# A change to a kernel

A Trainium2 kernel in raw Bass. Each change is traced through the code before it is run; then its result is given, and at the end why.

## The inputs

From the reference program:

~~~python
D_MODEL = 2048
BATCH = 1
SEQ = 256
DEPTH = 1
D_RNN = 2048
RNN_HEADS = 16
RNN_BLOCK = D_RNN // RNN_HEADS
CONV_WIDTH = 4
LRU_C = 8.0
MLA_HEADS = 16
Q_LORA = 512
KV_LORA = 512
QK_NOPE = 128
QK_ROPE = 64
V_HEAD = 128
ROPE_THETA = 10000.0
Q_BLOCK = 128
PEER_HEADS = 8
N_KEYS = 128
N_EXPERTS = N_KEYS * N_KEYS
D_KEY = 256
PEER_TOPK = 16
PEER_CHUNK = 128
DN_ALPHA = (2.0 * DEPTH) ** 0.25
DN_BETA = (8.0 * DEPTH) ** -0.25
LN_EPS = 1e-5
RMS_EPS = 1e-6
IN_WIDTHS = (D_RNN, D_RNN, Q_LORA, KV_LORA, QK_ROPE, D_MODEL, D_MODEL)
IN_COLS = sum(IN_WIDTHS)
IN_SPLITS = tuple(int(v) for v in np.cumsum(IN_WIDTHS)[:-1])
kernel_name = "hybrid_rglru_mla_peer_deepnorm_adaln"
~~~

The reference program's inputs, by name, type and shape:

~~~text
x: float32 [1, 256, 2048]
c: float32 [1, 2048]
positions: int32 [1, 256]
w_ada: float32 [1, 2048, 12288]
b_ada: float32 [1, 12288]
w_in: float32 [1, 2048, 9280]
conv_w: float32 [1, 4, 2048]
conv_b: float32 [1, 2048]
w_rg_a: float32 [1, 16, 128, 128]
b_rg_a: float32 [1, 2048]
w_rg_x: float32 [1, 16, 128, 128]
b_rg_x: float32 [1, 2048]
rg_lambda: float32 [1, 2048]
w_rnn_out: float32 [1, 2048, 2048]
q_norm_g: float32 [1, 512]
w_uq: float32 [1, 512, 3072]
kv_norm_g: float32 [1, 512]
w_ukv: float32 [1, 512, 4096]
w_mla_out: float32 [1, 2048, 2048]
w_o: float32 [1, 2048, 2048]
ln1_g: float32 [1, 2048]
ln1_b: float32 [1, 2048]
peer_wq: float32 [1, 2048, 2048]
peer_keys: float32 [1, 2, 128, 128]
peer_u: float32 [1, 16384, 2048]
peer_v: float32 [1, 16384, 2048]
ln2_g: float32 [1, 2048]
ln2_b: float32 [1, 2048]
~~~

## The kernel

This version passes the check below. Parts that the changes do not touch are left out, as marked.

~~~python
import math
from contextlib import ExitStack
import numpy as np
import concourse.bass as bass
from concourse import mybir
F32 = mybir.dt.float32
F32R = mybir.dt.float32r
U32 = mybir.dt.uint32
I32 = mybir.dt.int32
ALU = mybir.AluOpType
ACT = mybir.ActivationFunctionType
AX_X = mybir.AxisListType.X
P = 128
D = 2048
S = 256
NT = S // P
KT = D // P
# ... lines 18 to 28 left out
C_XR, C_GR, C_QC, C_KVC = 0, D, 2 * D, 2 * D + RANK
C_KR = C_KVC + RANK
C_GRNN = C_KR + ROPE
C_GMLA = C_GRNN + D
NORM_ROWS = ("ln1_g", "ln1_b", "ln2_b", "ln2_g")
UNIT = 2048
# ... lines 35 to 40 stand in the diff
FRONT, ARENA = 20480, 32520
K_ID, K_MASK, K_ROT, K_IOTA, K_INVF, K_ONES, K_END = 0, 128, 512, 640, 656, 657, 785
def constants():
    c = np.zeros((P, K_END), np.float32)
# ... lines 45 to 60 left out
def unit_rows(w, cols, width=512):
    v = w.reshape(4, 4, P, w.shape[1])
    u = np.stack([v[:, :, :, c:c + width] for c in cols])
    return np.ascontiguousarray(u.transpose(0, 1, 3, 2, 4)).reshape(len(cols) * 4 * P, 4 * width)
def columns_of(*vectors):
# ... lines 66 to 72 stand in the diff
    gates = np.stack([a[n][0].reshape(4, 4, P, P) for n in ("w_rg_a", "w_rg_x")])
    wide = range(0, D, 512)
    out = {
        "x": a["x"], "xT": a["x"][0].T.reshape(KT, P, S).transpose(1, 0, 2).reshape(P, KT * S),
        "par": columns_of(a["conv_w"], a["conv_b"], a["b_rg_a"], a["b_rg_x"], a["rg_lambda"], a["c"], a["q_norm_g"], a["kv_norm_g"], a["b_ada"]),
        "ln1_c": columns_of(a["ln1_g"], a["ln1_b"]), "positions": a["positions"], "w_ada": a["w_ada"],
        "ada_first": first.reshape(ADA_UNITS * P, UNIT),
        "w_in_u": unit_rows(w_in, IN_COLS), "w_gr_u": unit_rows(w_in, (C_GR, C_GR + 256), 256),
        "w_kr": np.concatenate([kr, kr], axis=2).reshape(P, KT * 2 * ROPE),
        "w_uqr": uq[:, :, :, NOPE:].transpose(1, 0, 2, 3).reshape(P, LT * HEADS * ROPE),
        "w_uq_h": uq[:, :, :, :NOPE].transpose(2, 1, 0, 3).reshape(HEADS * P, LT * NOPE),
        "w_ukv_h": ukv.transpose(2, 1, 0, 3).reshape(HEADS * P, LT * (NOPE + VH)),
        "w_rg": gates.transpose(1, 0, 3, 2, 4).reshape(4 * 2 * P, 4 * P),
        "keysT": a["peer_keys"][0].transpose(2, 0, 1).reshape(P, 2 * NK),
# ... lines 87 to 93 left out
class Chain:
    def __init__(self, eng, sem):
        self.eng, self.sem, self.base, self.n = eng, sem, 0, 0
    def do(self, ins):
        ins.then_inc(self.sem, 1)
        self.n += 1
        return ins
    def wait(self):
        self.eng.wait_ge(self.sem, self.base + self.n)
    def enter(self, i, first, per):
        self.kept, self.per = self.base + self.n, per
        self.base, self.n = i * per + (self.kept - first * per), 0
# ... lines 106 to 108 left out
def build(nc, t, out):
    with ExitStack() as ctx:
        def sem(name):
            return ctx.enter_context(nc.semaphore(name))
        with nc.sbuf_tensor("front", [P, FRONT], F32) as front, nc.sbuf_tensor("arena", [P, ARENA], F32) as arena:
            pass
        split = {n: ctx.enter_context(nc.sbuf_tensor(f"split_{n}", [P, words], F32R)) for n, words in (
            ("ring", RING * UNIT), ("f0", 2 * D), ("between0", 2 * D), ("pada", 2 * D), ("ht", KT * S), ("w0", 4096), ("w1", 4096), ("between1", 2048),
            ("hg", KT * S), ("g0", KT * S), ("between2", KT * S), ("ot", KT * S))}
        ps = ctx.enter_context(nc.psum_tensor("ps", [P, 8, 512], F32))
        R_RING, R_MODS, R_PADA = 0, 8192, 16384
        R_HT, R_WORK, R_HG, R_G, R_OT, R_SM = 0, 4096, 14336, 18432, 26624, 30720
        def at(off, n):
            return arena[:, off:off + n]
# ... lines 123 to 127 left out
        def small(n):
            sm[0] += n
            assert sm[0] <= ARENA
            return sm[0] - n
        ring = [infront(R_RING + UNIT * s, UNIT) for s in range(RING)]
        ring3 = [r.rearrange("p (t c) -> p t c", t=4) for r in ring]
# ... lines 134 to 140 stand in the diff
        cst = at(small(K_END), K_END)
        ident = cst[:, K_ID:K_ID + P]
        ones = cst[:, K_ONES:K_ONES + P]
        o_par = small(P + 24 + 6 * KT)
        colA = at(o_par, P)
        colB = at(o_par + P, 24)
        o_mod = o_par + P + 24
        modc = at(o_mod, 6 * KT)
# ... lines 149 to 156 stand in the diff
        snm = at(small(2), 2)
        ssum = at(small(2), 2)
        srec = at(small(2), 2)
        o_bn = [small(24) for _ in range(NT)]
        bn6 = [at3(o, 4, 6) for o in o_bn]
        mv2, rstd2 = (at3(small(2 * NT), NT, 2) for _ in range(2))
        shift2 = at(small(NT), NT)
        mv, rstd, shift = ([v[:, T, :] for T in range(NT)] for v in (mv2, rstd2, shift2.unsqueeze(2)))
        zraw = at(small(8), 8)
        zu = at(small(8), 8)
        zg = at(small(8), 8)
        zs = at(small(8), 8)
        idxu, idxv = (at(small(8), 8).bitcast(U32) for _ in range(2))
        o_gate = small(NT * EXPERTS)
        o_idx = small(NT * EXPERTS)
# ... lines 172 to 175 left out
        uqr = at3(R_G, LT, HEADS * ROPE)
        o_qr, o_qrs = R_G + 4096, R_G + 6144
# ... lines 178 to 190 left out
        half_flat = [infront(R_MODS + 3 * D + 1024 * i, 1024) for i in range(2)]
        half_w = [w.rearrange("p (t c) -> p t c", t=4) for w in half_flat]
        ada_acc = at(W + 9216, 1024)
        ada_raw = [at(o, 1024) for o in (R_G + 6144, R_G + 7168, R_G + 2048)]
# ... lines 195 to 199 left out
        wg_flat = [at(R_G + 3072 + 512 * k, 512) for k in range(2)]
        wg = at(R_G + 3072, 1024).rearrange("p (g h c) -> p g h c", g=2, h=4)
        def quad(off, j):
            return infront(off + S * j, S)
        x1 = [at(W + D * i, D) for i in range(NT)]
        h2 = [at(W + 2 * D + D * i, D) for i in range(NT)]
# ... lines 206 to 216 left out
        S_HT, S_HG, S_OT, S_MIX = (
            (split[h][:, :], split[l][:, :], off) for h, l, off in (
                ("f0", "ht", R_HT), ("w1", "hg", R_HG), ("ht", "ot", R_OT), ("w1", "g0", R_G)))
# ... lines 220 to 224 left out
        def by_tile(part):
            return part.rearrange("p (k s) -> p k s", k=KT)
        whi = [split["pada"][:, UNIT * i:UNIT * (i + 1)] for i in range(2)]
        wlo = [split["ring"][:, UNIT * i:UNIT * (i + 1)] for i in range(RING)]
        reused = [pada[1], mods[0], at(R_G, D), at(R_G + D, D)]
        wslot = ring + [pada[0]] + reused + [at(R_G + 3 * D, D), mods[3]] + reused + [pada[0]]
# ... lines 231 to 233 left out
        ln1 = [at(R_HG, D), at(R_HG + D, D)]
        ln2 = [at(R_G + 2 * D, D), at(R_OT, D)]
        ln_t = at(R_OT + D, D)
        norm_rows = arena[0:4, R_G + 2 * D:R_G + 3 * D]
        zeros = colA
        zeros4 = zeros.unsqueeze(1).to_broadcast([P, 4, P])
        qT = [at3(R_G + KT * S + 1024 * i, 4, S) for i in range(2)]
        uslot = [at(R_HG, D), at(R_HG + D, D), mods[1], mods[2]] + ring
        vslot = [at(R_G + 3 * D, D)] + reused + [pada[0], at(R_HT, D), at(R_HT + D, D)]
# ... lines 243 to 248 stand in the diff
        rows_need, rows_ok, ln2_rows_ok = (sem(n) for n in ("rows_need", "rows_ok", "ln2_rows_ok"))
        in_ln_cols = sem("in_ln_cols")
# ... lines 251 to 257 stand in the diff
        in_u = [sem(f"in_u{i}") for i in range(8)]
        in_v = [sem(f"in_v{i}") for i in range(8)]
        dve_s, act_s, pool_s = sem("dve_self"), sem("act_self"), sem("pool_self")
        rope_ok = sem("rope_ok")
        pool_gate, dve_gate = sem("pool_gate"), sem("dve_gate")
        ada_used = sem("ada_used")
        sigc_ok, y_need, y_ok = (sem(n) for n in ("sigc_ok", "y_need", "y_ok"))
        r_ok, sin_ok = sem("angles_ok"), sem("sin_ok")
        acc_ok, modc_done, hT_ok = (sem(n) for n in ("acc_ok", "modc_done", "hT_ok"))
        unit_used, out_act, out_dve = (sem(n) for n in ("unit_used", "out_act", "out_dve"))
# ... lines 268 to 283 left out
        ada_v = t["w_ada"][0].rearrange("(t p) c -> p t c", p=P)
        block = ctx.enter_context(nc.Block())
        def psblock(b):
            return ps[:, 2 * (b % 2):2 * (b % 2) + 2, :]
# ... lines 288 to 323 stand in the diff
                b = h % 2
                sp.dma_start(uq_flat[b], t["w_uq_h"][h * P:(h + 1) * P, :]).then_inc(in_head[b], 16)
                sp.dma_start(ukv_flat[b], t["w_ukv_h"][h * P:(h + 1) * P, :]).then_inc(in_head[b], 16)
# ... lines 327 to 329 left out
            def unit_load(b, s):
                sp.wait_ge(unit_used, 4 * b + s - 3)
                sp.dma_start(ring[s], input_unit(b, s)).then_inc(in_ring[s], 16)
# ... lines 333 to 335 left out
            for s in range(RING):
# ... lines 337 to 350 left out
            for b in range(B_XR + 3 + HEADS // 2, B_RNN):
                for s in range(RING):
                    unit_load(b, s)
            with sp.Fori(0, 4) as g:
                units("w_rnn_out_u", g, g + B_RNN)
            sp.dma_start(at(W + 8448, 2 * NK), t["keysT"]).then_inc(in_keys, 16)
            with sp.Fori(0, 2) as g:
                units("w_mla_out_u", g, g + B_MLA)
            sp.wait_ge(mod_used, 8 * KT)
            sp.dma_start(at3(W, NT, D), t["x"][0].rearrange("(t p) c -> p t c", p=P)).then_inc(in_x2, 16)
            sp.dma_start(ln_cols, t["ln1_c"]).then_inc(in_ln_cols, 16)
            with sp.Fori(2, 4) as g:
                units("w_mla_out_u", g, g + B_MLA)
            sp.wait_ge(unit_used, 4 * (B_RNN + 4))
            for i, n in enumerate(("ln1_g", "ln1_b")):
                sp.dma_start(ln1[i], bass.AP(t[n].tensor, t[n].offset, [[0, P], [1, D]])).then_inc(in_ln1, 16)
            with sp.Fori(0, 4) as g:
                units("w_o_u", g, g + B_O)
            def query_weights(u, landed):
# ... lines 370 to 376 stand in the diff
                query_weights(s, in_ring[s])
            for u in (4, 5, 7, 8):
                query_weights(u, in_wq[u])
            sp.wait_ge(out_dve, 14)
            query_weights(6, in_wq[6])
            sp.wait_ge(unit_used, 4 * B_WQ + 5)
            query_weights(15, in_wq[15])
            for s in range(RING):
                sp.wait_ge(unit_used, 4 * B_WQ + s + 6)
# ... lines 386 to 395 left out
        def _(pool):
            me = Chain(pool, pool_s)
            pool.wait_ge(rope_ok, 1)
            for i in range(4 * KT):
                if i >= 3:
                    pool.wait_ge(mod_used, i - 2)
                pool.dma_start(ada_raw[i % 3], ada_v[:, i % KT:i % KT + 1, 2 * D + 1024 * (i // KT):2 * D + 1024 * (i // KT + 1)].rearrange("p t c -> p (t c)")
                               ).then_inc(in_ada[i % 3], 16)
            def ada_load(n, kt):
                pool.wait_ge(mod_used, n * KT + (4 * KT + kt - 3))
                pool.dma_start(ada_raw2[kt % 4], ada_v[:, kt:kt + 1, bass.ds(n * 1024 + 4 * D, 1024)].rearrange("p t c -> p (t c)")
                               ).then_inc(in_ada2[kt % 4], 16)
            pool.wait_ge(h_oout, HEADS)
            with pool.Fori(0, 4) as n:
                for kt in range(KT):
                    ada_load(n, kt)
            for e in range(TOPK):
# ... lines 413 to 419 left out
                elif s >= 4:
                    pool.wait_ge(unit_used, 4 * B_WQ + s - 3)
                pool.indirect_dma_start(uslot[s], None, t["peer_u"][0], bass.IndirectOffsetOnAxis(arena[:, o_idx + e:o_idx + e + 1].bitcast(U32), 0)
                                        ).then_inc(in_u[s], 16)
            def index_group(ix, H, e):
                pool.sem_inc(pool_gate, 1)
                me.do(pool.tensor_copy(ix[:, e % 8:e % 8 + GROUP], arena[:, bass.ds(H * TOPK + (o_idx + e), GROUP)].bitcast(U32)))
                me.wait()
                pool.sem_inc(pool_gate, 1)
            def u_group(H, ahead, q):
# ... lines 430 to 434 left out
                for s in range(e % 8, e % 8 + GROUP):
                    pool.indirect_dma_start(uslot[s], None, t["peer_u"][0], bass.IndirectOffsetOnAxis(idxu[:, s:s + 1], 0)).then_inc(in_u[s], 16)
            def v_group(H, q):
# ... lines 438 to 440 left out
                for s in range(e % 8, e % 8 + GROUP):
                    pool.indirect_dma_start(vslot[s], None, t["peer_v"][0], bass.IndirectOffsetOnAxis(idxv[:, s:s + 1], 0)).then_inc(in_v[s], 16)
            def first_v(s):
                pool.wait_ge(unit_used, 4 * B_WQ + (10, 12, 13, 14, 15, 16, 16, 16)[s])
# ... lines 445 to 458 left out
            with pool.Fori(1, last - 2) as H:
# ... lines 460 to 482 left out
            def one(table, e, slots, landed):
                o, s = o_idx + last * TOPK + e, e % 8
                pool.indirect_dma_start(slots[s], None, t[table][0], bass.IndirectOffsetOnAxis(arena[:, o:o + 1].bitcast(U32), 0)).then_inc(landed[s], 16)
# ... lines 486 to 493 left out
        def _(pe):
            def mm(o, l, r, start, stop, **k):
                return pe.matmul(o, l, r, start=start, stop=stop, skip_group_check=True, **k)
            pe.wait_ge(in_cst, 16)
            def unit(b, s):
                o = psblock(b).rearrange("p b (h c) -> p (b h) c", h=2)
                pe.wait_ge(in_ring[s], 16 * (b + SLOT_BASE))
                w = ring[s][:, 0:1024].rearrange("p (t c) -> p t c", t=4)
                for k in range(4):
                    kt = 4 * s + k
                    for m in (2, 3):
# ... lines 505 to 546 stand in the diff
                pe.wait_ge(sq_ok, i + 1)
                for k in range(LT):
                    last = mm(ps[:, 6 + i, 0:S], ones, sq2[i][:, k, :], k == 0, k == LT - 1)
                last.then_inc(ssq_done, 1)
# ... lines 551 to 555 left out
            for g in range(4):
                if g == 1:
                    pe.wait_ge(std_ok, 2)
                for a in range(2):
                    for k in range(LT):
                        last = mm(ps[:, 4 + g, a * S:(a + 1) * S], uqr[:, k, (2 * g + a) * P:(2 * g + a + 1) * P], qcT[:, k, :], k == 0, k == LT - 1)
                last.then_inc(q_done, 1)
            unit(B_XR + 1, 1)
            for g in range(4):
                pe.wait_ge(q_out, g + 1)
                mm(ps[:, 4 + g, :], cst[:, K_ROT:K_ROT + P], at(o_qr + 512 * g, 512), True, True).then_inc(q_rot, 1)
            unit(B_XR + 1, 2)
            unit(B_XR + 1, 3)
            pe.wait_ge(q_rotout, 4)
# ... lines 570 to 576 stand in the diff
                    mm(ps[:, 4, 0:S], uq[b][:, k, 0:NOPE], qcT[:, k, :], k == 0, k == LT - 1)
                for k in range(LT):
                    last = mm(ps[:, 4, S:2 * S], ukv[b][:, k, 0:NOPE], kvT[:, k, :], k == 0, k == LT - 1)
                last.then_inc(h_qk, 1)
# ... lines 581 to 584 left out
                for T in range(NT):
                    for k in range(LT):
                        last = mm(ps[:, 7, T * P:(T + 1) * P], kvT[:, k, T * P:(T + 1) * P], ukv[b][:, k, NOPE:], k == 0, k == LT - 1)
# ... lines 588 to 595 left out
            def scores_of(h):
# ... lines 597 to 604 left out
                for T in range(NT):
                    o = ps[:, 5, T * P:(2 * T + 1) * P]
                    n = (T + 1) * P
                    mm(o, qn[:, T * P:(T + 1) * P], kn[:, 0:n], True, False)
                    last = mm(o, qro[half, T * P:(T + 1) * P], krT[half, 0:n], False, True)
                last.then_inc(h_s, 1)
            def values(h):
                pe.wait_ge(h_tout, h + 1)
                pe.wait_ge(h_vout, min(h + 2, HEADS))
                mm(ps[:, 7, S:S + P], vv[h % 2][:, 0, :], pT[:, 0, :], True, True)
                mm(ps[:, 7, S + P:2 * S], vv[h % 2][:, 0, :], pT[:, 1, :], True, False)
                mm(ps[:, 7, S + P:2 * S], vv[h % 2][:, 1, :], pT[:, 2, :], False, True).then_inc(h_o, 1)
            def gate(g, k):
# ... lines 618 to 623 left out
                for m in range(4):
                    last = mm(ps[:, 2 + m // 2, (m % 2) * S:(m % 2 + 1) * S], wg[:, k, m, :], quad(XC, m), True, True)
                last.then_inc(gates_done, 1)
            def mod_columns(src, part):
                for k in range(8):
                    last = mm(ps[:, 4, 8 * part + k:8 * part + k + 1], src[:, k * P:(k + 1) * P], ones[:, 0:1], True, True)
                last.then_inc(modc_done, 1)
            def head_unit(b, s):
# ... lines 632 to 650 left out
                last.then_inc(unit_used, 1)
# ... lines 652 to 678 left out
            def split_blocks(b0, src, evac, ready, first=0, rounds=2, between=None, behind=None):
                hi, lo = by_tile(src[0]), by_tile(src[1])
                with pe.Fori(first, rounds) as g:
                    for k2 in range(2):
# ... lines 683 to 686 left out
                        for s in range(RING):
# ... lines 688 to 691 left out
                            for k in range(4):
                                kt = 4 * s + k
                                start, end = kt == 0, kt == KT - 1
# ... lines 695 to 699 left out
                            last.then_inc(unit_used, 1)
# ... lines 701 to 714 left out
            def branch_blocks(first, rounds, between=None):
                split_blocks(B_G2, S_HT, lambda g, k: pe.wait_ge(out_act, g * 2 + (B_G2 + k - 1)),
                             first=first, rounds=rounds, between=between, ready=lambda s: pe.wait_ge(slo_ok, s + 1))
            def attended_blocks(first, rounds, behind):
                split_blocks(B_MLA, S_OT, lambda g, k: pe.wait_ge(out_dve, g * 2 + (5 + k)),
                             first=first, rounds=rounds, ready=lambda s: pe.wait_ge(slo_ok, 12), behind=behind)
            def output_blocks(first, rounds, behind=None):
                split_blocks(B_O, S_MIX, lambda g, k: pe.wait_ge(out_dve, g * 2 + (9 + k)),
                             first=first, rounds=rounds, ready=lambda s: pe.wait_ge(slo_ok, 12 + s + 1), behind=behind)
# ... lines 724 to 769 left out
            def query_unit(u, half=(0, 1, 2, 3), depth=(0, 1, 2, 3)):
# ... lines 771 to 776 left out
                else:
                    pe.wait_ge(in_ring[s], 16 * (B_WQ + SLOT_BASE))
# ... lines 779 to 804 left out
            for s in range(RING):
                pe.wait_ge(*((in_ring[s], 16 * (B_WQ + SLOT_BASE))))
# ... lines 807 to 819 left out
            query_unit(0, (2, 3)).then_inc(unit_used, 1)
            for s in range(1, RING):
                query_unit(s, (2, 3)).then_inc(unit_used, 1)
            for b in range(1, 4):
                pe.wait_ge(*((stage_ok, 1) if b == 1 else (out_act, B_RNN + b)))
                for s in range(RING):
                    query_unit(RING * b + s).then_inc(unit_used, 1)
# ... lines 827 to 830 left out
            def products(H, T, count=TOPK, end=False):
                for e in range(count):
# ... lines 833 to 835 left out
                    for j in range(4):
                        last = mm(ps[:, 4 * T + j, :], diag[q], vslot[q][:, j * 512:(j + 1) * 512], False, end and e == TOPK - 1)
                    last.then_inc(pv_done, 1)
            def last_products(H, T, count):
                pe.wait_ge(diag_ok, H * TOPK + TOPK)
                for e in range(TOPK - count, TOPK):
                    pe.wait_ge(in_v[e % 8], H * 32 + 32)
                for j in range(4):
                    for e in range(TOPK - count, TOPK):
                        last = mm(ps[:, 4 * T + j, :], diag[e % 8], vslot[e % 8][:, j * 512:(j + 1) * 512], False, e == TOPK - 1)
                    last.then_inc(y_done, 1)
            def row_broadcast(n):
                pe.wait_ge(in_rows, 64)
                pe.wait_ge(*((ln2_rows_ok, 1) if n == 3 else (rows_need, n + 1)))
                for j in range(4):
                    last = mm(ps[:, j, :], ident[0:4, n:n + 1].to_broadcast([4, P]), norm_rows[:, j * 512:(j + 1) * 512], True, True)
                last.then_inc(rows_ok, 1)
            pe.wait_ge(zero_ok, 1)
            for T in range(NT):
                pe.wait_ge(*((out_act, B_RNN + 5) if T == 0 else (mod_ok, 4)))
                for j in range(4):
                    mm(ps[:, 4 * T + j, :], zeros, zeros4, True, False)
# ... lines 858 to 865 left out
                with pe.Fori(1 if T == 0 else PH + 4, (T + 1) * PH - 1) as H:
                    products(H, T)
                if T == 0:
                    products(PH - 1, T, end=True)
                    pe.wait_ge(pv_done, 2 * GROUP + EXPERTS)
                    pe.sem_inc(y_done, 4)
                else:
                    products(NT * PH - 1, T, count=TOPK - 2)
                    last_products(NT * PH - 1, T, 2)
        @block.scalar
        def _(act):
            me = Chain(act, act_s)
            A = act.activation
            act.dma_start(cst, t["cst"]).then_inc(in_cst, 16)
            pos = t["positions"]
# ... lines 881 to 891 stand in the diff
            latent(B_QC, W, 6)
            latent(B_KVC, W + 1024, 2)
            act.wait_ge(kr_done, 1)
            A(krraw, ps[:, 4, 0:S], ACT.Copy).then_inc(kr_out, 1)
            def channels_out(b, off, func=ACT.Copy):
# ... lines 897 to 903 stand in the diff
                A(rs2[i], ps[:, 6 + i, 0:S], ACT.Sqrt, bias=eps_rms, scale=1.0 / RANK).then_inc(std_ok, 1)
            act.wait_ge(hT_ok, KT)
            A(S_HT[0], at(S_HT[2], KT * S), ACT.Copy).then_inc(shi_ok, 1)
# ... lines 907 to 909 left out
            def head_weight(i):
                b, s = B_SPLIT + i // RING, i % RING
                act.wait_ge(in_ring[s], 16 * (b + SLOT_BASE))
                if i == 0:
                    act.wait_ge(q_done, 4)
                else:
                    act.wait_ge(unit_used, 4 * b + s - 1 if i > 1 else 4 * B_XR + 5)
# ... lines 917 to 921 left out
                A(wh[0], ring[s][:, 0:1024], ACT.Copy)
                A(wh[1], ring[s][:, 1024:2048], ACT.Copy).then_inc(whi_ok, 1)
            head_weight(0)
            head_weight(1)
            act.wait_ge(unit_used, 4 * (B_XR + 2))
# ... lines 927 to 941 left out
            def recurrence(g):
# ... lines 943 to 948 left out
                for m in range(4):
                    last = A(quad(TP, m), quad(RR, m), ACT.Tanh, scale=sp4[:, 4 * g + m:4 * g + m + 1])
                last.then_inc(tanh_ok, 1)
                act.wait_ge(gelu_in, g + 1)
                A(at(GT, 1024), at(GT, 1024), ACT.Sigmoid, scale=GELU_S).then_inc(gelu_ok, 1)
                act.wait_ge(tanh_ok, g + 1)
                A(infront(TP, 1024), infront(TP, 1024), ACT.Sqrt).then_inc(sqrt_ok, 1)
                if g == 3:
                    act.wait_ge(unit_used, 4 * B_SPLIT + 26)
# ... lines 958 to 960 left out
            for h in range(HEADS):
# ... lines 962 to 982 left out
                A(sc[:, P:3 * P], sc[:, P:3 * P], ACT.Exp, bias=snm[:, 1:2], scale=SM_SCALE, accum_out=ssum[:, 1:2]).then_inc(h_exp, 1)
# ... lines 984 to 994 left out
            def weight(g, b, s):
                act.wait_ge(in_ring[s], g * 32 + 16 * (b + SLOT_BASE))
                act.wait_ge(unit_used, g * 8 + (4 * b + s - 1))
                A(whi[s % 2], ring[s], ACT.Copy).then_inc(whi_ok, 1)
# ... lines 999 to 1013 left out
            def branch_gate(g, b):
                k = b % 2
                act.wait_ge(unit_used, g * 8 + 4 * (b + 1))
# ... lines 1017 to 1051 left out
            def norm(T, c, n):
                act.wait_ge(shift_ok, n)
                x = x1[T][:, 512 * c:512 * (c + 1)]
                A(x, x, ACT.Identity, bias=shift[T], scale=rstd[T][:, 1:2]).then_inc(norm_ok, 1)
# ... lines 1056 to 1061 left out
            def stage_scores(H, ahead):
                A(stage, arena[:, bass.ds(H * (2 * NK) + (R_OT + ahead * 2 * NK), 2 * NK)], ACT.Copy).then_inc(stage_ok, 1)
            def gate_exp(H, ahead):
                act.wait_ge(best_ok, H + (ahead + 1))
                A(gexp, best, ACT.Exp, bias=negbest, accum_out=gsum).then_inc(gexp_ok, 1)
            def query(b):
                k = b % 2
                act.wait_ge(unit_used, 4 * (B_WQ + b + 1))
                if b >= 2:
                    act.wait_ge(sc_done, b - 1)
                A(at(R_G + KT * S + 1024 * k, 1024), ps[:, 2 * k:2 * k + 2, :].rearrange("p b c -> p (b c)"), ACT.Copy).then_inc(out_act, 1)
            def scores_out(b):
                act.wait_ge(sc_done, b + 1)
                for T in range(NT):
                    A(at(R_OT + D * T + 512 * b, 512), ps[:, 4 + 2 * (b % 2) + T, :], ACT.Copy).then_inc(sc_out, 1)
# ... lines 1077 to 1084 left out
            def diagonals(H, q):
                act.wait_ge(a_ok, H * (TOPK // GROUP) + (q + 3))
                for i in range(GROUP):
                    e = q * GROUP + i
                    act.wait_ge(pv_done, H * TOPK + (e + 1))
                    A(diag[e % 8], ident, ACT.Copy, scale=arena[:, bass.ds(H * TOPK + (o_gate + e), 1)]).then_inc(diag_ok, 1)
# ... lines 1091 to 1106 left out
            act.wait_ge(unit_used, 4 * (B_WQ + 1))
            A(at(R_G + KT * S + 512, 512), ps[:, 1, :], ACT.Copy).then_inc(out_act, 1)
# ... lines 1109 to 1183 left out
        def _(dve):
# ... lines 1185 to 1195 left out
            def softplus():
                me.do(TS(lt[3], lam_c, -1.0, None, ALU.mult))
                me.wait()
                me.do(TT(lt[0], lt[3], lam_c, ALU.max))
                me.wait()
                dve.sem_inc(y_need, 1)
                dve.wait_ge(y_ok, 1)
                me.do(TS(lt[2], lt[1], 2.0, None, ALU.add))
                me.wait()
                me.do(V.reciprocal(lt[2], lt[2]))
                me.wait()
                me.do(TT(lt[1], lt[1], lt[2], ALU.mult))
                me.wait()
                me.do(TT(lt[2], lt[1], lt[1], ALU.mult))
                me.wait()
                me.do(TS(lt[4], lt[2], 1.0 / 19.0, None, ALU.mult))
                me.wait()
                for k in range(17, 2, -2):
                    me.do(STT(lt[4], lt[4], 1.0 / k, lt[2], ALU.add, ALU.mult))
                    me.wait()
                me.do(STT(lt[4], lt[4], 1.0, lt[1], ALU.add, ALU.mult))
                me.do(TS(lt[3], lt[3], 0.0, 4.0, ALU.max, ALU.mult))
                me.wait()
                me.do(STT(sp4, lt[4], 8.0, lt[3], ALU.mult, ALU.add))
                me.wait()
                me.do(TS(sigc, sp4, -2.0, None, ALU.mult))
                me.wait()
# ... lines 1223 to 1243 left out
                dve.sem_inc(r_ok, 1)
            def sines():
                dve.wait_ge(sin_ok, 2)
                me.do(V.tensor_copy(sinT, pt[3]))
# ... lines 1248 to 1260 stand in the diff
                    else:
                        TS(part, raw, cact[:, 0:1], None, ALU.mult).then_inc(ada_used, 1)
# ... lines 1263 to 1281 stand in the diff
            dve.wait_ge(krot_done, 1)
            me.wait()
            me.do(TT(rt, krraw, cosT, ALU.mult))
# ... lines 1285 to 1364 left out
            def modulate(g, first, last):
                for kt in range(first, last):
                    i = KT * g + kt
                    dve.wait_ge(in_ada[i % 3], 16 * (i // 3 + 1))
                    if kt:
                        dve.wait_ge(mod_used, i)
                        STT(ada_acc, ada_raw[i % 3], cact[:, kt:kt + 1], ada_acc, ALU.mult, ALU.add).then_inc(mod_used, 1)
# ... lines 1372 to 1378 stand in the diff
                o, w = (0, 4096) if j is None else (1024 * j, 1024)
                dve.wait_ge(shi_ok, n)
                TT(src[1][:, o:o + w], at(src[2] + o, w), src[0][:, o:o + w].bitcast(F32), ALU.subtract).then_inc(slo_ok, 4 if j is None else 1)
            def low_channels(j):
                dve.wait_ge(unit_used, 4 * (B_XR + 1) + j + 1)
                low(S_HT, 1, j)
            def head_weight(i):
                s, wh = i % RING, head_high(i)
                dve.wait_ge(whi_ok, i + 1)
                for j in range(2):
                    part = slice(1024 * j, 1024 * (j + 1))
                    last = TT(wlo[s][:, part], ring[s][:, part], wh[j].bitcast(F32), ALU.subtract)
                last.then_inc(wlo_ok, 1)
            def weight(g, b, s):
                dve.wait_ge(whi_ok, g * 8 + (4 * (b - B_SPLIT) + s + 1))
                TT(wlo[s], ring[s], whi[s % 2].bitcast(F32), ALU.subtract).then_inc(wlo_ok, 1)
            def first_weight(s):
                dve.wait_ge(in_ring[s], 16 * (B_G2 + SLOT_BASE))
                V.tensor_copy(whi[s], ring[s]).then_inc(whi_ok, 1)
# ... lines 1398 to 1446 left out
            dve.wait_ge(unit_used, 4 * B_G2)
# ... lines 1448 to 1471 left out
            def chunk_rows(g, i):
                part = front[:, bass.ds(g * 1024 + o_acc2, 1024)]
                for kt in (2 * i, 2 * i + 1):
                    dve.wait_ge(in_ada2[kt % 4], g * 64 + 16 * (kt // 4 + 1))
                    if kt:
                        dve.wait_ge(mod_used, g * KT + (4 * KT + kt))
                        STT(part, ada_raw2[kt % 4], cact[:, kt:kt + 1], part, ALU.mult, ALU.add).then_inc(mod_used, 1)
                    else:
                        TS(part, ada_raw2[0], cact[:, 0:1], None, ALU.mult).then_inc(mod_used, 1)
            last_part = infront(o_acc2 + 3 * 1024, 1024)
            def last_rows(g, i):
                dve.wait_ge(in_ada2[i % 4], g * 32 + (3 * 64 + 16 * (i // 4 + 1)))
                dve.wait_ge(mod_used, g * 8 + (7 * KT + i))
                STT(last_part, ada_raw2[i % 4], cact[:, bass.ds(g * 8 + i, 1)], last_part, ALU.mult, ALU.add).then_inc(mod_used, 1)
# ... lines 1486 to 1495 left out
            def gated(j, g, b):
                k = b % 2
                dve.wait_ge(unit_used, g * 8 + 4 * (b + 1))
# ... lines 1499 to 1519 left out
            def gated_out(g, b):
                k = b % 2
                dve.wait_ge(unit_used, g * 8 + 4 * (b + 1))
# ... lines 1523 to 1578 left out
            dve.wait_ge(unit_used, 4 * B_WQ)
# ... lines 1580 to 1676 left out
            for e in range(TOPK):
# ... lines 1678 to 1680 left out
                dve.wait_ge(in_u[s], 16 * (first_u[:e + 1].count(s)))
# ... lines 1682 to 1774 left out
~~~

## The check

Each version is built for the chip and then run in the instruction-level simulator with its race detector on. The run must end, and the outputs must be finite and agree with the reference within bounds. A version can fail by a data race, a semaphore race, a deadlock, NaN or inf, wrong values, a read of memory that it has not written, or a refusal by the build. The simulator fills memory that was never written with NaN and refuses most reads of bytes that still belong to an earlier tile.

## Change 1, to the kernel above

~~~diff
--- before.py
+++ after.py
@@ -35,6 +35,7 @@
 RING = 4
 B_QC, B_KVC, B_XR, B_G, B_G2, B_RNN, B_MLA, B_O, B_WQ, B_END = 0, 1, 2, 10, 12, 18, 22, 26, 30, 34
 ADA_UNITS = 2 * KT
+CHUNKS = 8
 SLOT_BASE = ADA_UNITS // RING - B_XR
 B_SPLIT = B_XR + 2
 GROUP = 4
@@ -66,7 +67,7 @@
     return np.ascontiguousarray(np.concatenate([np.reshape(v, (-1, P)) for v in vectors]).T)
 def layouts(a):
     w_in, w_ada = a["w_in"][0], a["w_ada"][0]
-    first = w_ada[:, :2 * D].reshape(2, RING, 2, P, 2, 4, 512).transpose(5, 0, 1, 3, 2, 4, 6)
+    first = w_ada[:, :2 * D].reshape(RING, 4, P, 2, CHUNKS, 256).transpose(4, 0, 2, 1, 3, 5)
     uq = a["w_uq"][0].reshape(LT, P, HEADS, NOPE + ROPE)
     ukv = a["w_ukv"][0].reshape(LT, P, HEADS, NOPE + VH)
     kr = w_in[:, C_KR:C_KR + ROPE].reshape(KT, P, ROPE).transpose(1, 0, 2)
@@ -134,7 +135,7 @@
         mods = [infront(R_MODS + D * i, D) for i in range(4)]
         pada = [infront(R_PADA + D * i, D) for i in range(2)]
         hT = at3(R_HT, KT, S)
-        acc = at(R_G + KT * S, 2 * D).rearrange("p (j h c) -> p j h c", j=4, h=2)
+        acc = at(R_G + KT * S, 2 * D).rearrange("p (j h c) -> p j h c", j=CHUNKS, h=2)
         early_flat = [at(R_HG, D), at(R_HG + D, D), mods[0], pada[0], pada[1], mods[1]]
         early_w = [p.rearrange("p (t c) -> p t c", t=4) for p in early_flat]
         eps_rms, eps_ln = at(small(1), 1), at(small(1), 1)
@@ -149,8 +150,8 @@
         conv_c, convb_c, ba_c, bx_c, lam_c = (colA[:, a:b] for a, b in ((0, 64), (64, 80), (80, 96), (96, 112), (112, 128)))
         sigc = at(small(16), 16)
         cact = at(small(16), 16)
-        sh1 = at(small(4), 4)
-        sc1 = at(small(4), 4)
+        sh1 = at(small(2), 2)
+        sc1 = at(small(2), 2)
         sp4 = at(small(16), 16)
         lt = [at(R_WORK + 9856 + 16 * i, 16) for i in range(5)]
         smx = at(small(2), 2)
@@ -243,6 +244,7 @@
         first_u = (0, 1, 2, 3, 4, 5, 6, 7, 0, 1, 2, 3, 4, 5, 6, 7)
         diag = [at(W + 8192 + P * i, P) for i in range(8)]
         in_cst, in_par, in_pos, in_xT, in_kr = (sem(n) for n in ("in_cst", "in_par", "in_pos", "in_xT", "in_kr"))
+        in_xT0 = sem("in_xT0")
         in_ring = [sem(f"in_ring{i}") for i in range(RING)]
         in_head = [sem(f"in_head{i}") for i in range(2)]
         in_wg, in_x2, in_ln1, in_rows, in_keys = (sem(n) for n in ("in_wg", "in_x2", "in_ln1", "in_rows", "in_keys"))
@@ -251,7 +253,7 @@
         in_wq = {u: sem(f"in_wq{u}") for u in (4, 5, 6, 7, 8, 9, 10, 15)}
         half_done, score0_done, half_ok, h2T1_out = (sem(n) for n in ("half_done", "score0_done", "half_ok", "h2T1_out"))
         in_early = [sem(f"in_early{i}") for i in range(6)]
-        halves_used = sem("halves_used")
+        halves_used, early_used = sem("halves_used"), sem("early_used")
         in_ada = [sem(f"in_ada{i}") for i in range(3)]
         in_ada2 = [sem(f"in_ada2_{i}") for i in range(4)]
         mod_used, col_ok = sem("mod_used"), sem("col_ok")
@@ -288,36 +290,41 @@
         @block.sync
         def _(sp):
             sp.dma_start(at(o_par, P + 24 + 6 * KT), t["par"]).then_inc(in_par, 16)
-            def ada(j, i, first):
+            def ada(j):
                 for s in range(RING):
-                    if not first:
-                        sp.wait_ge(ada_used, i * 8 + (16 * j + 2 * (s - 3)))
-                    sp.dma_start(ring[s], t["ada_first"][bass.ds(i * (RING * P) + (8 * j + s) * P, P), :]).then_inc(in_ring[s], 16)
+                    if j:
+                        sp.wait_ge(ada_used, KT * (j - 1) + 4 * (s + 1))
+                    sp.dma_start(ring[s], t["ada_first"][(RING * j + s) * P:(RING * j + s + 1) * P, :]).then_inc(in_ring[s], 16)
             def input_unit(b, s):
                 return t["w_in_u"][(4 * b + s) * P:(4 * b + s + 1) * P, :]
             def half_unit(h, s):
                 return t["w_gr_u"][(4 * h + s) * P:(4 * h + s + 1) * P, :]
-            for j in range(4):
+            for j in range(CHUNKS):
+                u, k = j // 2, j % 2
+                ada(j)
                 if j == 0:
-                    ada(0, 0, True)
-                    sp.dma_start(at(R_HT, KT * S), t["xT"]).then_inc(in_xT, 16)
-                with sp.Fori(1 if j == 0 else 0, 2) as i:
-                    ada(j, i, False)
+                    sp.dma_start(at(R_HT, 2 * S), t["xT"][:, 0:2 * S]).then_inc(in_xT0, 16)
                 for c, b in enumerate((B_QC, B_KVC, B_XR)):
-                    if j >= 2:
-                        sp.wait_ge(unit_used, 3 * j - 5 + c)
-                    sp.dma_start(early_flat[3 * (j % 2) + c], input_unit(b, j)).then_inc(in_early[3 * (j % 2) + c], 16)
-                if j >= 2:
-                    sp.wait_ge(halves_used, j - 1)
-                sp.dma_start(half_flat[j % 2], half_unit(0, j)).then_inc(in_head[j % 2], 16)
+                    if j >= 4:
+                        sp.wait_ge(unit_used if k else early_used, 3 * (u - 2) + c + 1)
+                    i, before = 3 * (u % 2) + c, 2 * (u // 2) + k
+                    if before:
+                        sp.wait_ge(in_early[i], 16 * before)
+                    sp.dma_start(early_flat[i][:, 1024 * k:1024 * (k + 1)], input_unit(b, u)[:, 1024 * k:1024 * (k + 1)]).then_inc(in_early[i], 16)
+                if j >= 4:
+                    sp.wait_ge(halves_used, j - 3)
+                if before:
+                    sp.wait_ge(in_head[u % 2], 16 * before)
+                sp.dma_start(half_flat[u % 2][:, 512 * k:512 * (k + 1)], half_unit(0, u)[:, 512 * k:512 * (k + 1)]).then_inc(in_head[u % 2], 16)
                 if j == 0:
                     sp.dma_start(at(R_OT, KT * 2 * ROPE), t["w_kr"]).then_inc(in_kr, 16)
+                    sp.dma_start(at(R_HT + 2 * S, (KT - 2) * S), t["xT"][:, 2 * S:]).then_inc(in_xT, 16)
             def units(w, g, b):
                 for s in range(RING):
                     sp.wait_ge(unit_used, b * RING + (s - 3))
                     sp.dma_start(ring[s], t[w][bass.ds(g * (RING * P) + s * P, P), :]).then_inc(in_ring[s], 16)
             sp.dma_start(at(R_G, LT * HEADS * ROPE), t["w_uqr"]).then_inc(in_uqr, 16)
-            sp.wait_ge(ada_used, 2 * ADA_UNITS)
+            sp.wait_ge(ada_used, CHUNKS * KT)
             for s in range(RING):
                 sp.dma_start(ring[s][:, 0:1024], half_unit(1, s)).then_inc(in_ring[s], 16)
             def head_weights(h):
@@ -370,7 +377,7 @@
                 sp.dma_start(wslot[u], t["peer_wq_u"][u * P:(u + 1) * P, :]).then_inc(landed, 16)
             sp.wait_ge(slo_ok, 16)
             query_weights(9, in_wq[9])
-            sp.wait_ge(modc_done, 12)
+            sp.wait_ge(modc_done, CHUNKS + 8)
             query_weights(10, in_wq[10])
             for s in range(RING):
                 sp.wait_ge(unit_used, 4 * B_WQ + s - 3)
@@ -505,42 +512,46 @@
                         last = mm(o[:, m, :], w[:, k, (m - 2) * P:(m - 1) * P], hT[:, kt, :], kt == 0 and m % 2 == 0, kt == KT - 1)
                 last.then_inc(unit_used, 1)
             def early_half(j):
-                pe.wait_ge(in_head[j % 2], 16 * (j // 2 + 1))
-                for k in range(4):
-                    kt = 4 * j + k
+                u, h = j // 2, j % 2
+                pe.wait_ge(in_head[u % 2], 16 * (2 * (u // 2) + h + 1))
+                for k in (2 * h, 2 * h + 1):
+                    kt = 4 * u + k
                     for m in range(2):
-                        last = mm(ps[:, 5, m * S:(m + 1) * S], half_w[j % 2][:, k, m * P:(m + 1) * P], hT[:, kt, :], kt == 0 and m == 0, kt == KT - 1)
+                        last = mm(ps[:, 5, m * S:(m + 1) * S], half_w[u % 2][:, k, m * P:(m + 1) * P], hT[:, kt, :], kt == 0 and m == 0, kt == KT - 1)
                 last.then_inc(halves_used, 1)
             def ada_columns(j):
                 pe.wait_ge(acc_ok, j + 1)
                 for h in range(2):
-                    for k in range(4):
-                        o = S + 8 * j + 4 * h + k
+                    for k in range(2):
+                        o = S + 4 * j + 2 * h + k
                         last = mm(ps[:, 4, o:o + 1], acc[:, j, h, k * P:(k + 1) * P], ones[:, 0:1], j == 0 and h == 0 and k == 0, True)
                 last.then_inc(modc_done, 1)
             def early_unit(j, c):
                 o = ps[:, (6, 2, 0)[c]:(6, 2, 0)[c] + 2, :].rearrange("p b (h c) -> p (b h) c", h=2)
-                i = 3 * (j % 2) + c
-                pe.wait_ge(in_early[i], 16 * (j // 2 + 1))
-                for k in range(4):
-                    kt = 4 * j + k
+                u, h = j // 2, j % 2
+                i = 3 * (u % 2) + c
+                pe.wait_ge(in_early[i], 16 * (2 * (u // 2) + h + 1))
+                for k in (2 * h, 2 * h + 1):
+                    kt = 4 * u + k
                     for m in range(4):
                         last = mm(o[:, m, :], early_w[i][:, k, m * P:(m + 1) * P], hT[:, kt, :], kt == 0 and m % 2 == 0, kt == KT - 1)
-                last.then_inc(unit_used, 1)
+                last.then_inc(unit_used if h else early_used, 1)
             ada_columns(0)
-            for j in range(4):
-                pe.wait_ge(hT_ok, 4 * j + 4)
-                for c in range(3 if j < 3 else 2):
+            for j in range(CHUNKS):
+                end = j == CHUNKS - 1
+                pe.wait_ge(hT_ok, 2 * j + 2)
+                for c in range(2 if end else 3):
                     early_unit(j, c)
-                pe.wait_ge(in_kr, 16)
-                for kt in range(4 * j, 4 * j + 4):
+                if j == 0:
+                    pe.wait_ge(in_kr, 16)
+                for kt in range(2 * j, 2 * j + 2):
                     last = mm(ps[:, 4, 0:S], krw[:, kt, :], hT[:, kt, :], False, kt == KT - 1)
-                if j < 3:
+                if not end:
                     ada_columns(j + 1)
                     early_half(j)
             last.then_inc(kr_done, 1)
-            early_unit(3, 2)
-            early_half(3)
+            early_unit(CHUNKS - 1, 2)
+            early_half(CHUNKS - 1)
             pe.wait_ge(kr_out, 1)
             mm(ps[:, 4, 0:S], cst[:, K_ROT:K_ROT + P], krraw, True, True).then_inc(krot_done, 1)
             for i in range(2):
@@ -570,7 +581,7 @@
             pe.wait_ge(lat_ok, 2)
             def queries(h):
                 b = h % 2
-                pe.wait_ge(in_head[b], 32 * (h // 2 + 2))
+                pe.wait_ge(in_head[b], 32 * (h // 2 + 3))
                 if h and h % 4 == 0:
                     pe.wait_ge(col_ok, h // 4)
                 for k in range(LT):
@@ -881,11 +892,11 @@
             act.dma_start(pt[0].bitcast(I32), bass.AP(pos.tensor, pos.offset, [[0, P], [1, S]])).then_inc(in_pos, 16)
             act.wait_ge(in_par, 16)
             A(sigc, colB[:, 0:16], ACT.Sigmoid).then_inc(sigc_ok, 1)
-            act.wait_ge(y_need, 1)
-            A(lt[1], lt[0], ACT.Exp, scale=-1.0).then_inc(y_ok, 1)
             act.wait_ge(r_ok, 1)
             A(pt[3], pt[2], ACT.Sin).then_inc(sin_ok, 1)
             A(pt[4], pt[2], ACT.Sin, scale=0.5).then_inc(sin_ok, 1)
+            act.wait_ge(y_need, 1)
+            A(lt[1], lt[0], ACT.Exp, scale=-1.0).then_inc(y_ok, 1)
             def latent(b, off, bank):
                 act.wait_ge(unit_used, 10 + b)
                 A(at(off, 1024), ps[:, bank:bank + 2, :].rearrange("p b c -> p (b c)"), ACT.Copy).then_inc(out_act, 1)
@@ -897,7 +908,7 @@
                 act.wait_ge(unit_used, 4 * (b + 1))
                 A(off, psblock(b).rearrange("p b c -> p (b c)"), func).then_inc(out_act, 1)
             channels_out(B_XR, infront(XR, 1024))
-            act.wait_ge(halves_used, 4)
+            act.wait_ge(halves_used, CHUNKS)
             A(infront(GR, 512), ps[:, 5, :], ACT.Copy)
             for i in range(2):
                 act.wait_ge(ssq_done, i + 1)
@@ -1248,13 +1259,13 @@
                 me.do(TT(pt[4], pt[4], pt[4], ALU.mult))
                 me.wait()
                 me.do(TS(cosT, pt[4], -2.0, 1.0, ALU.mult, ALU.add))
-            for j in range(4):
-                part = at(R_G + KT * S + 1024 * j, 1024)
+            for j in range(CHUNKS):
+                part = at(R_G + KT * S + 512 * j, 512)
                 for kt in range(KT):
-                    i, s = kt // 8, kt // 2 % RING
-                    if kt % 2 == 0:
-                        dve.wait_ge(in_ring[s], j * 32 + 16 * (i + 1))
-                    raw = ring[s][:, kt % 2 * 1024:(kt % 2 + 1) * 1024]
+                    s = kt // 4
+                    if kt % 4 == 0:
+                        dve.wait_ge(in_ring[s], 16 * (j + 1))
+                    raw = ring[s][:, kt % 4 * 512:(kt % 4 + 1) * 512]
                     if kt:
                         dve.wait_ge(ada_used, j * KT + kt)
                         STT(part, raw, cact[:, kt:kt + 1], part, ALU.mult, ALU.add).then_inc(ada_used, 1)
@@ -1263,19 +1274,20 @@
                 dve.wait_ge(ada_used, j * KT + KT)
                 dve.sem_inc(acc_ok, 1)
                 dve.wait_ge(modc_done, j + 1)
-                dve.wait_ge(in_xT, 16)
-                me.do(TT(sh1, ps[:, 4, S + 8 * j:S + 8 * j + 4], modc[:, 4 * j:4 * j + 4], ALU.add))
-                me.do(TT(sc1, ps[:, 4, S + 8 * j + 4:S + 8 * j + 8], modc[:, KT + 4 * j:KT + 4 * j + 4], ALU.add))
-                me.wait()
-                for k in range(4):
-                    h = at(R_HT + 1024 * j + S * k, S)
+                if j < 2:
+                    dve.wait_ge(in_xT if j else in_xT0, 16)
+                me.do(TT(sh1, ps[:, 4, S + 4 * j:S + 4 * j + 2], modc[:, 2 * j:2 * j + 2], ALU.add))
+                me.do(TT(sc1, ps[:, 4, S + 4 * j + 2:S + 4 * j + 4], modc[:, KT + 2 * j:KT + 2 * j + 2], ALU.add))
+                me.wait()
+                for k in range(2):
+                    h = at(R_HT + 512 * j + S * k, S)
                     TS(h, h, sc1[:, k:k + 1], sh1[:, k:k + 1], ALU.mult, ALU.add).then_inc(hT_ok, 1)
-                if j == 0:
-                    softplus()
                 if j == 1:
                     angles()
-                if j == 2:
+                if j == 3:
                     sines()
+                if j == 5:
+                    softplus()
             for i, lat in enumerate((qcT, kvT)):
                 dve.wait_ge(out_act, i + 1)
                 TT(sq2[i], lat, lat, ALU.mult).then_inc(sq_ok, 1)
@@ -1372,7 +1384,7 @@
                     else:
                         TS(ada_acc, ada_raw[i % 3], cact[:, 0:1], None, ALU.mult).then_inc(mod_used, 1)
             def columns(n, count):
-                dve.wait_ge(modc_done, 4 + n + count)
+                dve.wait_ge(modc_done, CHUNKS + n + count)
                 c = modc[:, 2 * KT + 8 * n:2 * KT + 8 * (n + count)]
                 TT(c, c, ps[:, 4, 0:8 * count], ALU.add).then_inc(col_ok, 1)
             def low(src, n, j=None):
~~~

### Trace

1. The diff in order.
   - `CHUNKS = 8`; `first` in `layouts` is regrouped; `acc` is viewed with j=8.
   - `sh1`, `sc1` shrink from 4 to 2 words; new semaphores `in_xT0`, `early_used`.
   - SP: `ada(j)` is unrolled, `xT` is loaded in two parts, early and half weights are loaded in halves, and the final `ada_used` wait changes.
   - SP later: the `modc_done` threshold becomes 16.
   - PE: `early_half`, `ada_columns`, `early_unit` and the chunk loop (banks 0-7, `halves_used`, `modc_done`, `unit_used`, `early_used`); `queries` waits 32 more on `in_head`.
   - ACT: the Exp for softplus moves behind the two Sin; the `halves_used` threshold is 8.
   - DVE: eight accumulation chunks, two hT tiles each; `angles`, `sines`, `softplus` at j = 1, 3, 5; `columns` gets the new base.

2. Does the DRAM layout match the reader? Rows split as s*512 + t*128 + p, so kt = 4s+t; columns split as h*2048 + chunk*256 + c. After `transpose(4, 0, 2, 1, 3, 5)` the order is chunk, s, p, t, h, c. Row `(RING * j + s) * P + p` has 4*2*256 = 2048 words = UNIT, and 8*4 = 32 units = ADA_UNITS. DVE takes `kt % 4 * 512` of slot `kt // 4`: tile t, both h. `part` is 512 words at 512j, and the view gives c = 4096/(8*2) = 256. These agree.

3. Ring reuse. Chunk j, slot s waits `KT * (j - 1) + 4 * (s + 1)`. For j=1, s=0 that is 4: kt 0..3 read. For j=4, s=2 it is 60: kt 11 of chunk 3. For j=7, s=3 it is 112. Each is exactly the last read of the slot. DVE waits `16 * (j + 1)` on a slot, one load per chunk, and a new load is issued only after the former was consumed. The total is 8 loads = 128 per slot, as SLOT_BASE = 6 needs: unit(3, s) waits 16*9 = 144 after `half_unit(1, s)`. The wait `CHUNKS * KT` = 128 guards that load. Closed.

4. Early weights. For j: u=j//2, k=j%2, slot i=3*(u%2)+c, before=2*(u//2)+k.
   - j=0: before 0, count reaches 16, PE waits 16. j=1: SP waits 16, then 32, PE waits 32.
   - j=4: waits 32, reaches 48; PE waits 16*(2+0+1) = 48. j=7: waits 48, reaches 64; PE waits 64.

   SP waits for the earlier load before issuing the next on the same semaphore, so partial increments cannot mix; the Trainium skill's DMA page warns of exactly that for two DMAs in flight on one semaphore.
   Overwrite: j=4 replaces the first half used by j=0 and waits `early_used` c+1; even chunks increment it in c order. j=5 waits `unit_used` c+1 from j=1. j=6 and j=7 wait 4+c, from j=2 and j=3. Right.
   The columns `1024 * k` hold tiles 2k and 2k+1 of 512, and PE reads `(2 * h, 2 * h + 1)`. The total of `unit_used` is 4*3 = 12; at j=7 it gets 10, 11, then 12, as `latent` waits (10, 11).

5. Half weights. The column split is 512k out of 4x256: two tiles. j>=4 waits `halves_used` j-3, the completion of chunk j-4, the same slot half. `before` survives the c loop with the same value. Each `in_head` ends at 64; head 0 adds 32, so the wait must be 96 = 32*(0+3); h=2 gives 128. The ACT wait for 8 matches eight increments.

6. Can the new order deadlock? SP `ada(j)` needs DVE accumulation j-1. That needs DVE past chunk j-2, hence `modc_done` j-1, from `ada_columns(j - 2)`. PE reaches that after `early_unit(j - 3, ...)`, whose loads SP issued earlier. At j=4 SP also waits `early_used` 1..3 and `halves_used` 1; `early_half(0)` follows `ada_columns(1)`, which needs only `ada(1)`. At j=7 it waits for products of chunk 3, already fed. PE's `in_kr` load is issued at j=0. No cycle.

7. hT and xT. Columns 0:2S are guarded by `in_xT0` for j=0, the rest by `in_xT` at j=1, and later chunks follow on the same engine. The write is `R_HT + 512 * j + S * k`, kt = 2j+k. PE waits `hT_ok` 2j+2: 2, 10 at j=4, 16 at j=7, which is also ACT's KT. The second DMA starts at R_HT+512, clear of chunk 0. Closed.

8. PSUM bank 4. `ada_columns` writes S+4j+2h+k, reaching S+31; DVE reads S+4j..+1 for shift and +2..+3 for scale, adding `modc` 2j and KT+2j. Only the very first matmul clears the bank's bits; the krw sums in 0:S start with clear bits and accumulate afterwards, as the Trainium skill's PSUM page describes. Does DVE's read meet a PE write in bank 4? After `ada_columns(j + 1)` PE runs only `early_half(j)` in bank 5, then waits `hT_ok` 2j+4, which follows DVE's `me.wait()` on the reads. The next bank 4 write is later. For j=7 the final krw group also stands behind `hT_ok` 16. Closed.
   Banks 0-3, 6, 7: start only at kt==0 with even m, one clear per bank; later chunks add. Bank 5 clears only at kt 0, m 0. Closed.

9. `sh1`/`sc1` reuse: the write for chunk j+1 stands behind `modc_done` j+2, which PE signals after `hT_ok` 2j+2, so the former TS reads are complete. Two-word operands suffice for k in 0..1.

10. ACT/DVE order. ACT: sigc, wait `r_ok`, two Sin, wait `y_need`, Exp. DVE: angles (j=1), sines (j=3), softplus (j=5). The same order, so no cross wait. Softplus writes `sigc` after all earlier uses that it followed before, and `sp4` is needed only by the recurrence. Its scratch `lt` is arena 13952..14031, clear of the early weights starting at 14336 and of hT. If `pt` shared those bytes, the Sin reads precede `sin_ok` 2 and DVE's own reads are covered by `me.wait()` in chunk 4. Could `lt` now strike `sinT` or `cosT`, which formerly were written after softplus? Their addresses are in omitted lines; nothing printed shows an overlap. `latent` writes only W..W+2047 later.

11. Does `w_uqr` arriving at R_G disturb anything moved? SP has passed `ada_used` 112 by then, so DVE has finished the accumulations of chunk 6, past softplus and sines. `acc` starts at R_G+4096, where the 4096-word load ends. Closed.

12. Later counts. `modc_done` was 4 plus 8; now 8 plus 8 = 16 in SP, and `columns` waits 8+n+count. `early_used` starts at zero and has one producer. Readers of these semaphores in omitted lines cannot be checked. `small` shrinks by 4 words, so the assert is safer.

13. Weighing. Every printed count, layout and reuse agrees. The riskiest new access is the j=4 overwrite of the first halves, closed by `sp.wait_ge(unit_used if k else early_used, 3 * (u - 2) + c + 1)`. What remains is the later softplus scratch against unseen addresses. The forecast is a pass.

Verdict before the run: it passes the check (chance of passing: 84 in 100).

### Result

The version passed the check. It also gave the right result on a Trainium2 chip.

## Why change 1 passed

A near version failed with a data race:

~~~text
RaceCondition: Single-core race (core 0)
WRITE(front) without proper synchronization with prior op READ(front) which is DVE instruction #176, but this WRITE is only synchronized with DVE instructions through #171. The current op is SDMA packets on HWDGE queue of SP (qSPDynamicHW) engines 0,1,2,3,4,5,6,7,8,9,10,11,12,13,14,15 (#69 on engine 0).
[cut]
~~~

From that version to this one:

~~~diff
--- before.py
+++ after.py
@@ -325,5 +325,5 @@
                     sp.dma_start(ring[s], t[w][bass.ds(g * (RING * P) + s * P, P), :]).then_inc(in_ring[s], 16)
             sp.dma_start(at(R_G, LT * HEADS * ROPE), t["w_uqr"]).then_inc(in_uqr, 16)
-            sp.wait_ge(ada_used, 2 * ADA_UNITS)
+            sp.wait_ge(ada_used, CHUNKS * KT)
             for s in range(RING):
                 sp.dma_start(ring[s][:, 0:1024], half_unit(1, s)).then_inc(in_ring[s], 16)
~~~

The rule comes from the code: here a load may overwrite a ring slot that the accumulation reads only when `ada_used` has counted every DVE accumulation that reads the bytes it replaces. The change raises that count from 4*16 = 64 to `CHUNKS * KT` = 8*16 = 128, one increment per accumulation.

The ring is next written by `sp.dma_start(ring[s][:, 0:1024], half_unit(1, s))`. The last earlier wait in `ada(j)` is j=7, s=3: 16*6 + 4*4 = 112. That shows chunk 6 read, but none of chunk 7's sixteen reads. `sp.wait_ge(ada_used, CHUNKS * KT)` covers those.

The near version kept `2 * ADA_UNITS` = 64, the exact total before the change. SP had already passed 112, so 64 held nothing. The message names an SP-queue write to `front` against the read of DVE instruction #176, synchronized only through #171. The pair is likely a `half_unit(1, s)` load and a chunk 7 accumulation, since only this wait differs. Which slot was hit is not printed. The DMA is issued by SP, so DVE's program order gives it no protection; only the semaphore does.

The other reuses hold as well: from j=4 the early-weight loads wait for `early_used` or `unit_used` and the half-weight loads for `halves_used`, and SP waits for the earlier of these loads to land before it issues the next one on the same `in_early` or `in_head` semaphore.

The trace in hindsight. The forecast was right. Step 3 decided it: it counted the last slot wait as 112, the total as 128, and named `CHUNKS * KT` as the guard of the `half_unit(1, s)` load, which is the wait the near version lacked. Step 13 ranked the j=4 early-half overwrite as riskiest; its closing line is sound too. Step 10 left the addresses of `pt`, `sinT` and `cosT` open, and step 12 left readers in omitted lines open; the pass settles both for the checked run.

To carry over. When an accumulation is cut into more chunks, recount the total of its per-step semaphore and check each later absolute wait on it, above all the one guarding the next use of the buffer: an old total that is now too low passes early and lets the next DMA overwrite bytes still being read.
